# Loading the relative-bias table head by head in the prompt attention stage, and the pool engine's waits for it

A Trainium2 kernel in raw Bass, reviewed for correctness before it was run.

## The reference

~~~python
import math
import jax
import jax.numpy as jnp
from jax import lax
import numpy as np
D_MODEL = 1024
BATCH = 1
SEQ = 512
DEPTH = 2
DEC_BATCH = 8
DEC_SEQ = 4
PAST_LEN = 512
PAGE_SIZE = 128
NSA_HEADS = 8
NSA_GROUPS = 2
NSA_HPG = NSA_HEADS // NSA_GROUPS
NSA_DH = 64
NSA_WIDTH = NSA_HEADS * NSA_DH
NSA_SCALE = NSA_DH ** -0.5
CMP_LEN = 32
CMP_STRIDE = 16
CMP_RATIO = CMP_LEN // CMP_STRIDE
CMP_HID = 128
SEL_LEN = 64
SEL_TOP = 16
WINDOW = 512
SEL_QBLOCK = 64
WIN_QBLOCK = 128
HG_HEADS = 4
HG_DK = 128
HG_DV = 128
HG_WIDTH = HG_HEADS * HG_DV
HG_CHUNK = 64
REL_BUCKETS = 32
REL_MAX_DIST = 128
D_FF = 2816
N_ADA = 9
EPS = 1e-6
IN_SIZES = (NSA_WIDTH, 6 * NSA_GROUPS * NSA_DH, 3 * NSA_HEADS, HG_HEADS * HG_DK, HG_HEADS * HG_DK, HG_WIDTH, HG_WIDTH, D_MODEL, D_MODEL)
D_IN = NSA_WIDTH + 6 * NSA_GROUPS * NSA_DH + 3 * NSA_HEADS + 2 * HG_HEADS * HG_DK + 2 * HG_WIDTH + 2 * D_MODEL
kernel_name = 'nsa_hgrn2_macaron_adaln_step'
def rmsnorm(x, g):
    xf = x.astype(jnp.float32)
    y = xf * lax.rsqrt(jnp.mean(xf * xf, axis=-1, keepdims=True) + EPS)
    return (y * g.astype(jnp.float32)).astype(x.dtype)
def modulate(x, shift, scale):
    return x * (1 + scale) + shift
def swiglu(x, w_in, w_out):
    a, b = jnp.split(x @ w_in, 2, axis=-1)
    return (jax.nn.silu(a) * b) @ w_out
def rel_bucket(dist):
    n = jnp.maximum(dist, 0)
    exact = REL_BUCKETS // 2
    large = exact + (jnp.log(jnp.maximum(n, 1).astype(jnp.float32) / exact)
                     / math.log(REL_MAX_DIST / exact) * (REL_BUCKETS - exact)).astype(jnp.int32)
    return jnp.where(n < exact, n, jnp.minimum(large, REL_BUCKETS - 1))
def masked_softmax(logits, mask):
    logits = jnp.where(mask, logits, -jnp.inf)
    m = jnp.max(logits, axis=-1, keepdims=True)
    m = jnp.where(jnp.isfinite(m), m, 0.0)
    e = jnp.exp(logits - m)
    s = jnp.sum(e, axis=-1, keepdims=True)
    return e / jnp.where(s > 0, s, 1.0)
def gqa_probs(q, k, mask, bias):
    B, Lq = q.shape[:2]
    qg = q.reshape(B, Lq, NSA_GROUPS, NSA_HPG, NSA_DH)
    logits = jnp.einsum('bqgrd,bkgd->bgrqk', qg, k, preferred_element_type=jnp.float32) * NSA_SCALE
    logits = logits + bias.reshape(NSA_GROUPS, NSA_HPG, Lq, -1).astype(jnp.float32)
    return masked_softmax(logits, mask)
def gqa_apply(p, v):
    B, _, _, Lq, _ = p.shape
    o = jnp.einsum('bgrqk,bkgd->bqgrd', p.astype(v.dtype), v)
    return o.reshape(B, Lq, NSA_HEADS, NSA_DH)
def compress(kv, w1, b1, w2, b2, n_cmp):
    B = kv.shape[0]
    n_sub = n_cmp + CMP_RATIO - 1
    sub = kv[:, :n_sub * CMP_STRIDE].reshape(B, n_sub, CMP_STRIDE, NSA_GROUPS, NSA_DH)
    h = b1
    for r in range(CMP_RATIO):
        h = h + jnp.einsum('bnjgd,jde->bnge', sub[:, r:r + n_cmp], w1[r])
    return jnp.einsum('bnge,ed->bngd', jax.nn.silu(h), w2) + b2
def block_overlap(n_cmp, n_sel):
    c0 = np.arange(n_cmp) * CMP_STRIDE
    s0 = np.arange(n_sel) * SEL_LEN
    return ((c0[:, None] <= s0[None] + SEL_LEN - 1) & (c0[:, None] + CMP_LEN - 1 >= s0[None])).astype(np.float32)
def sel_attend(q, idx, q_pos, ksb, vsb, table_g):
    B, Lq = q.shape[:2]
    n = idx.shape[-1]
    pick = jax.vmap(jax.vmap(lambda blocks, i: blocks[i]))
    kg = pick(ksb, idx).reshape(B, NSA_GROUPS, Lq, n * SEL_LEN, NSA_DH)
    vg = pick(vsb, idx).reshape(B, NSA_GROUPS, Lq, n * SEL_LEN, NSA_DH)
    kpos = (idx[..., None] * SEL_LEN + jnp.arange(SEL_LEN)).reshape(B, NSA_GROUPS, Lq, n * SEL_LEN)
    dist = q_pos[:, None] - kpos
    bias = table_g[jnp.arange(NSA_GROUPS)[None, :, None, None], rel_bucket(dist)]
    qg = q.reshape(B, Lq, NSA_GROUPS, NSA_HPG, NSA_DH)
    logits = jnp.einsum('bqgrd,bgqkd->bgrqk', qg, kg, preferred_element_type=jnp.float32) * NSA_SCALE
    logits = logits + jnp.moveaxis(bias, -1, 2).astype(jnp.float32)
    p = masked_softmax(logits, (dist >= 0)[:, :, None])
    o = jnp.einsum('bgrqk,bgqkd->bqgrd', p.astype(vg.dtype), vg)
    return o.reshape(B, Lq, NSA_HEADS, NSA_DH)
def nsa_mixer(q, kv_new, gates, past_kv, win_buf, w1, b1, w2, b2, rel_table):
    B, L = q.shape[:2]
    q_pos0 = 0 if past_kv is None else past_kv.shape[1]
    q_pos = q_pos0 + jnp.arange(L)
    full = kv_new[:, :, :4] if past_kv is None else jnp.concatenate([past_kv, kv_new[:, :, :4]], axis=1)
    T = full.shape[1]
    n_cmp = (T - CMP_LEN) // CMP_STRIDE + 1
    k_cmp = compress(full[:, :, 0], w1[0], b1[0], w2[0], b2[0], n_cmp)
    v_cmp = compress(full[:, :, 1], w1[1], b1[1], w2[1], b2[1], n_cmp)
    dist_c = q_pos[:, None] - (jnp.arange(n_cmp) * CMP_STRIDE + (CMP_LEN - 1))[None, :]
    p_cmp = gqa_probs(q, k_cmp, dist_c >= 0, jnp.moveaxis(rel_table[rel_bucket(dist_c)], -1, 0))
    o_cmp = gqa_apply(p_cmp, v_cmp)
    n_sel = -(-T // SEL_LEN)
    overlap = jnp.asarray(block_overlap(n_cmp, n_sel), dtype=p_cmp.dtype)
    score = jnp.einsum('bgrqc,cs->bgqs', p_cmp, overlap)
    blk = jnp.arange(n_sel)[None, :]
    cur = (q_pos // SEL_LEN)[:, None]
    forced = (blk == 0) | (blk == cur) | (blk == cur - 1)
    score = jnp.where(forced, jnp.inf, jnp.where(blk <= cur, score, -jnp.inf))
    _, idx = lax.top_k(score, min(SEL_TOP, n_sel))
    pad = n_sel * SEL_LEN - T
    def to_blocks(a):
        a = jnp.pad(a, ((0, 0), (0, pad), (0, 0), (0, 0)))
        return a.reshape(B, n_sel, SEL_LEN, NSA_GROUPS, NSA_DH).transpose(0, 3, 1, 2, 4)
    ksb, vsb = to_blocks(full[:, :, 2]), to_blocks(full[:, :, 3])
    table_g = rel_table.reshape(REL_BUCKETS, NSA_GROUPS, NSA_HPG).transpose(1, 0, 2)
    if L > SEL_QBLOCK and L % SEL_QBLOCK == 0:
        nb = L // SEL_QBLOCK
        qs = q.reshape(B, nb, SEL_QBLOCK, NSA_HEADS, NSA_DH).transpose(1, 0, 2, 3, 4)
        ids = idx.reshape(B, NSA_GROUPS, nb, SEL_QBLOCK, -1).transpose(2, 0, 1, 3, 4)
        ps = q_pos.reshape(nb, SEL_QBLOCK)
        def sel_block(args):
            qb, ib, pb = args
            return sel_attend(qb, ib, pb, ksb, vsb, table_g)
        o_sel = lax.map(sel_block, (qs, ids, ps)).transpose(1, 0, 2, 3, 4).reshape(B, L, NSA_HEADS, NSA_DH)
    else:
        o_sel = sel_attend(q, idx, q_pos, ksb, vsb, table_g)
    if win_buf is None:
        nb = L // WIN_QBLOCK
        kw_len = WIN_QBLOCK + WINDOW
        rows = (jnp.arange(nb) * WIN_QBLOCK)[:, None] + jnp.arange(kw_len)[None, :]
        kpos = rows - WINDOW
        wkv = jnp.pad(kv_new[:, :, 4:], ((0, 0), (WINDOW, 0), (0, 0), (0, 0), (0, 0)))[:, rows]
        dist = q_pos.reshape(nb, WIN_QBLOCK)[:, :, None] - kpos[:, None, :]
        mask = (dist >= 0) & (dist < WINDOW) & (kpos[:, None, :] >= 0)
        bias = jnp.moveaxis(rel_table[rel_bucket(dist)], -1, 1)
        qb = q.reshape(B, nb, WIN_QBLOCK, NSA_HEADS, NSA_DH)
        band = jax.vmap(lambda qq, kk, vv, mm, bb: gqa_apply(gqa_probs(qq, kk, mm, bb), vv),
                        in_axes=(1, 1, 1, 0, 0), out_axes=1)
        o_win = band(qb, wkv[:, :, :, 0], wkv[:, :, :, 1], mask, bias).reshape(B, L, NSA_HEADS, NSA_DH)
        new_win = kv_new[:, -min(WINDOW, L):, 4:]
    else:
        wkv = jnp.concatenate([win_buf, kv_new[:, :, 4:]], axis=1)
        kpos = q_pos0 - win_buf.shape[1] + jnp.arange(wkv.shape[1])
        dist = q_pos[:, None] - kpos[None, :]
        mask = (dist >= 0) & (dist < WINDOW)
        p_win = gqa_probs(q, wkv[:, :, 0], mask, jnp.moveaxis(rel_table[rel_bucket(dist)], -1, 0))
        o_win = gqa_apply(p_win, wkv[:, :, 1])
        new_win = wkv[:, -win_buf.shape[1]:]
    o = gates[:, :, 0, :, None] * o_cmp + gates[:, :, 1, :, None] * o_sel + gates[:, :, 2, :, None] * o_win
    return o.reshape(B, L, NSA_WIDTH), new_win
def hgrn_scan(q, k, v, logf, s0):
    B, L, H, _ = q.shape
    DV = v.shape[-1]
    C = math.gcd(L, HG_CHUNK)
    nc = L // C
    def chunks(a):
        return a.astype(jnp.float32).reshape(B, nc, C, H, a.shape[-1]).transpose(1, 0, 3, 2, 4)
    causal = jnp.tril(jnp.ones((C, C), dtype=bool))[:, :, None]
    def step(s, inp):
        qc, kc, vc, lc = inp
        b = jnp.cumsum(lc, axis=2)
        decay = jnp.exp(jnp.where(causal, b[:, :, :, None, :] - b[:, :, None, :, :], -jnp.inf))
        a = jnp.einsum('bhtk,bhsk,bhtsk->bhts', qc, kc, decay)
        o = jnp.einsum('bhtk,bhkv->bhtv', qc * jnp.exp(b), s) + jnp.einsum('bhts,bhsv->bhtv', a, vc)
        b_last = b[:, :, -1:, :]
        s = jnp.exp(b_last[:, :, 0, :, None]) * s + jnp.einsum('bhsk,bhsv->bhkv', kc * jnp.exp(b_last - b), vc)
        return s, o
    s, o = lax.scan(step, s0.astype(jnp.float32), (chunks(q), chunks(k), chunks(v), chunks(logf)))
    return o.transpose(1, 0, 3, 2, 4).reshape(B, L, H, DV), s
def hgrn2_mixer(q_raw, f_raw, i_raw, g_raw, lb, s0, gain):
    B, L = q_raw.shape[:2]
    q = jax.nn.silu(q_raw.reshape(B, L, HG_HEADS, HG_DK))
    fz = f_raw.reshape(B, L, HG_HEADS, HG_DK).astype(jnp.float32)
    logf = jnp.log(lb + (1 - lb) * jax.nn.sigmoid(fz))
    k = (1 - lb) * jax.nn.sigmoid(-fz)
    o, s = hgrn_scan(q, k, i_raw.reshape(B, L, HG_HEADS, HG_DV), logf, s0)
    o = rmsnorm(o.astype(q_raw.dtype), gain) * jax.nn.silu(g_raw.reshape(B, L, HG_HEADS, HG_DV))
    return o.reshape(B, L, HG_WIDTH), s
def setup_inputs(seed: int = 0) -> dict:
    key = jax.random.key(seed)
    ks = jax.random.split(key, 25)
    f32 = jnp.float32
    def nrm(k, shape, scale):
        return jax.random.normal(k, shape, f32) * scale
    n_pages = PAST_LEN // PAGE_SIZE
    n_used = DEC_BATCH * n_pages
    n_pool = n_used + (n_used + 3) // 4
    page_table = jax.random.permutation(ks[0], n_pool)[:n_used].reshape(DEC_BATCH, n_pages).astype(jnp.int32)
    w_buf = min(WINDOW, PAST_LEN)
    return {
        'x_prompt': nrm(ks[1], (BATCH, SEQ, D_MODEL), 1.0),
        'x_sample': nrm(ks[2], (DEC_BATCH, DEC_SEQ, D_MODEL), 1.0),
        'cache_nsa_kv': nrm(ks[3], (DEPTH, n_pool, PAGE_SIZE, 4, NSA_GROUPS, NSA_DH), 1.0),
        'state_win_kv': nrm(ks[4], (DEPTH, DEC_BATCH, w_buf, 2, NSA_GROUPS, NSA_DH), 1.0),
        'state_hgrn': nrm(ks[5], (DEPTH, DEC_BATCH, HG_HEADS, HG_DK, HG_DV), 0.5),
        'page_table': page_table,
        'c_prompt': nrm(ks[6], (BATCH, D_MODEL), 1.0),
        'c_sample': nrm(ks[7], (DEC_BATCH, D_MODEL), 1.0),
        'norm_g': 1.0 + nrm(ks[8], (DEPTH, 3, D_MODEL), 0.02),
        'ada_w': nrm(ks[9], (DEPTH, D_MODEL, N_ADA * D_MODEL), 0.5 * D_MODEL ** -0.5),
        'ada_b': nrm(ks[10], (DEPTH, N_ADA * D_MODEL), 0.02),
        'ffn_w_in': nrm(ks[11], (DEPTH, 2, D_MODEL, 2 * D_FF), D_MODEL ** -0.5),
        'ffn_w_out': nrm(ks[12], (DEPTH, 2, D_FF, D_MODEL), D_FF ** -0.5),
        'w_in': nrm(ks[13], (DEPTH, D_MODEL, D_IN), D_MODEL ** -0.5),
        'cmp_w1': nrm(ks[14], (DEPTH, 2, CMP_RATIO, CMP_STRIDE, NSA_DH, CMP_HID), (CMP_LEN * NSA_DH) ** -0.5),
        'cmp_b1': nrm(ks[15], (DEPTH, 2, CMP_HID), 0.02),
        'cmp_w2': nrm(ks[16], (DEPTH, 2, CMP_HID, NSA_DH), CMP_HID ** -0.5),
        'cmp_b2': nrm(ks[17], (DEPTH, 2, NSA_DH), 0.02),
        'rel_table': nrm(ks[18], (REL_BUCKETS, NSA_HEADS), 0.5),
        'hgrn_lb_logits': nrm(ks[19], (DEPTH, HG_HEADS * HG_DK), 1.0),
        'hgrn_norm_g': 1.0 + nrm(ks[20], (DEPTH, HG_DV), 0.02),
        'w_branch_nsa': nrm(ks[21], (DEPTH, NSA_WIDTH, D_MODEL), NSA_WIDTH ** -0.5),
        'w_branch_hgrn': nrm(ks[22], (DEPTH, HG_WIDTH, D_MODEL), HG_WIDTH ** -0.5),
        'w_out': nrm(ks[23], (DEPTH, D_MODEL, D_MODEL), D_MODEL ** -0.5),
        'final_g': 1.0 + nrm(ks[24], (D_MODEL,), 0.02),
    }
def reference(x_prompt, x_sample, cache_nsa_kv, state_win_kv, state_hgrn, page_table,
              c_prompt, c_sample, norm_g, ada_w, ada_b, ffn_w_in, ffn_w_out, w_in,
              cmp_w1, cmp_b1, cmp_w2, cmp_b2, rel_table, hgrn_lb_logits, hgrn_norm_g,
              w_branch_nsa, w_branch_hgrn, w_out, final_g):
    lb = jnp.cumsum(jax.nn.softmax(hgrn_lb_logits.astype(jnp.float32), axis=0), axis=0)
    lb = (lb - lb[:1]).reshape(DEPTH, HG_HEADS, HG_DK)
    splits = [int(s) for s in np.cumsum(IN_SIZES)[:-1]]
    def trunk(x, c, past_fn):
        B, L, _ = x.shape
        kv_rows, win_bufs, hg_states = [], [], []
        for l in range(DEPTH):
            past_kv, win_buf, s0 = past_fn(l)
            mods = (jax.nn.silu(c) @ ada_w[l] + ada_b[l]).reshape(B, N_ADA, 1, D_MODEL)
            shift, scale, gate = mods[:, 0::3], mods[:, 1::3], mods[:, 2::3]
            n = modulate(rmsnorm(x, norm_g[l, 0]), shift[:, 0], scale[:, 0])
            x = x + 0.5 * gate[:, 0] * swiglu(n, ffn_w_in[l, 0], ffn_w_out[l, 0])
            n = modulate(rmsnorm(x, norm_g[l, 1]), shift[:, 1], scale[:, 1])
            qa, kva, ga, qb, fb, ib, gb, ma, mb = jnp.split(n @ w_in[l], splits, axis=-1)
            kv_new = kva.reshape(B, L, 6, NSA_GROUPS, NSA_DH)
            o_a, new_win = nsa_mixer(qa.reshape(B, L, NSA_HEADS, NSA_DH), kv_new,
                                     jax.nn.sigmoid(ga.reshape(B, L, 3, NSA_HEADS)), past_kv, win_buf,
                                     cmp_w1[l], cmp_b1[l], cmp_w2[l], cmp_b2[l], rel_table)
            o_b, s_new = hgrn2_mixer(qb, fb, ib, gb, lb[l], s0, hgrn_norm_g[l])
            merged = jax.nn.sigmoid(ma) * (o_a @ w_branch_nsa[l]) + jax.nn.sigmoid(mb) * (o_b @ w_branch_hgrn[l])
            x = x + gate[:, 1] * (merged @ w_out[l])
            n = modulate(rmsnorm(x, norm_g[l, 2]), shift[:, 2], scale[:, 2])
            x = x + 0.5 * gate[:, 2] * swiglu(n, ffn_w_in[l, 1], ffn_w_out[l, 1])
            kv_rows.append(kv_new[:, :, :4])
            win_bufs.append(new_win)
            hg_states.append(s_new)
        return rmsnorm(x, final_g), jnp.stack(kv_rows), jnp.stack(win_bufs), jnp.stack(hg_states)
    n_seq, n_pages = page_table.shape
    def prompt_past(l):
        return None, None, jnp.zeros((x_prompt.shape[0], HG_HEADS, HG_DK, HG_DV), jnp.float32)
    def sample_past(l):
        past = cache_nsa_kv[l][page_table].reshape(n_seq, n_pages * PAGE_SIZE, 4, NSA_GROUPS, NSA_DH)
        return past, state_win_kv[l], state_hgrn[l]
    y_prompt, kv_p, win_p, hg_p = trunk(x_prompt, c_prompt, prompt_past)
    y_sample, kv_s, win_s, hg_s = trunk(x_sample, c_sample, sample_past)
    return (y_prompt, y_sample, kv_p, kv_s, win_p, win_s, hg_p, hg_s)
_drawn_inputs = setup_inputs
def setup_inputs(seed=0):
    import zlib
    import numpy as np
    out = dict(_drawn_inputs(seed))
    spreads = {}
    factors = {'cache_nsa_kv': 2.777,
     'norm_g': 2.896,
     'cmp_b1': 48.447,
     'cmp_b2': 49.258,
     'rel_table': 3.831,
     'hgrn_norm_g': 8.0,
     'final_g': 8.129}
    for name, (base, spread) in spreads.items():
        noise = np.random.default_rng([zlib.crc32(name.encode()), seed]).standard_normal(out[name].shape)
        drawn = base * np.exp(spread * noise) if base else spread * noise
        out[name] = jnp.asarray(drawn.astype(out[name].dtype))
    for name, factor in factors.items():
        out[name] = (out[name] * factor).astype(out[name].dtype)
    return out
~~~

## The kernel before

This version passed the check below.

Parts that the change does not touch are left out, as marked.

~~~python
from contextlib import ExitStack, contextmanager
import math
import numpy as np
import concourse.bass as bass
from concourse import mybir
F32, F32R, I32, U32 = mybir.dt.float32, mybir.dt.float32r, mybir.dt.int32, mybir.dt.uint32
ALU, ACT = mybir.AluOpType, mybir.ActivationFunctionType
P = 128
D, DEPTH, D_FF = 1024, 2, 2816
SEQ, NB, NI, PAST, PAGE = 512, 8, 4, 512, 128
NSMP = NB * NI
T = SEQ + NSMP
HALF = T // 2
DC = D // P
NSEQ = 1 + NB
HEADS, GROUPS, R, DH = 8, 2, 4, 64
HG = 4
NKV = 6
CMP_STRIDE = 16
NPAGE = PAST // PAGE
NCMP = (PAST - 32) // 16 + 1
NSUB = NCMP + 1
BUCKETS, MAXDIST = 32, 128
EPS = 1e-6
NEG = -1e30
FLOOR = -1e29
FFN_PARTS = (12, 10)
KMAX = max(FFN_PARTS)
PIECES = 3
TOKT = [(t * P, P) for t in range(SEQ // P)] + [(SEQ, NSMP)]
LEVELS = [64, 32, 16, 8, 4, 2, 1, 0]
Q0, KV0, HQ0, HF0, HI0, HO0, GATE0 = 0, 4, 10, 14, 18, 22, 26
NPC = 27
NPOOL = NB * PAST // PAGE * 5 // 4
C_KV, C_GATE = 512, 1280
C_HG = C_GATE + 3 * HEADS
C_MA = C_HG + 4 * 512
C_MB = C_MA + D
# ... lines 39 to 87 left out
def strided(ap, *dims):
    return bass.AP(ap.tensor, ap.offset, [list(ap.ap[0])] + [list(d) for d in dims])
@contextmanager
def stage(nc, *names):
    with ExitStack() as ctx:
        sems = [ctx.enter_context(nc.semaphore(f"{n}_{nc.next_id()}")) for n in names]
# ... lines 94 to 97 left out
class Weights:
    NAMES = ("raw_full0", "raw_full1", "hi_done", "lo_done", "mm_done")
    def __init__(self, nc, ctx, sems, k):
        self.raw_full, (self.hi_done, self.lo_done, self.mm_done) = sems[0:2], sems[2:5]
        sb = lambda n, dt: ctx.enter_context(nc.sbuf_tensor(f"{n}_{nc.next_id()}", [P, k, P], dt))
# ... lines 103 to 203 left out
class NormSems:
    NAMES = ("sq_done", "st_done", "sd_done", "rs_done", "xr_done", "sm_done", "sa_done", "af_done", "nh_done",
# ... lines 206 to 214 left out
def trunk(nc, a, o):
    ctx = ExitStack()
    with ctx:
        def sb(name, shape, dt=F32, at=ctx):
            return at.enter_context(nc.sbuf_tensor(f"{name}_{nc.next_id()}", shape, dt))
        def ps(name, banks, at):
            return at.enter_context(nc.psum_tensor(f"{name}_{nc.next_id()}", [P, banks, 512], F32))
        rv_dram = nc.dram_tensor("rel_rev", (HEADS, P, 640), F32, kind="Internal").ap()
        gate_dram = nc.dram_tensor("gate_rows", (NB, 3 * HEADS, NI), F32, kind="Internal").ap()
        n_dram = nc.dram_tensor("n_parts", (2, P, DC * T), F32, kind="Internal").ap()
# ... lines 225 to 240 left out
        with stage(nc, "loaded", "set_done", "dve_done", "tr_done", "ev_done", "sil_done", "la_done",
# ... lines 242 to 252 left out
            newc = sb("newc", [33, 16, 2 * NSMP], at=st)
            table = sb("table", [33, HEADS], at=st)
            la = sb("la", [33, NI, P], at=st)
            lj = sb("lj", [33, 16, P], at=st)
            revs = sb("revs", [HEADS, 640], at=st)
            sm = sb("sm", [P, 6, HG], at=st)
            pt = [ps(f"pt{i}", 1, st) for i in range(2)]
# ... lines 260 to 270 left out
            def _(sp):
# ... lines 272 to 295 left out
                sp.wait_ge(rev_ev, 2)
                sp.dma_start(rv_dram, strided(revs[:, :], [0, P], [1, 640])).then_inc(rev_out, 16)
                sp.wait_ge(rev_out, 16)
                sp.wait_ge(loaded, 16 * (n_loads + DEPTH))
            @block.vector
            def _(dve):
# ... lines 302 to 308 left out
                for i in range(NI):
                    dve.tensor_copy(strided(la[:, i, i:], [32, 4], [NI, HEADS]),
                                    strided(table[:, :], [0, 4], [1, HEADS])).then_inc(la_done, 1)
                    dve.tensor_copy(strided(lj[:, i, i:], [NI * P + 32, 4], [NI, HEADS]),
                                    strided(table[:, :], [0, 4], [1, HEADS])).then_inc(la_done, 1)
                for n, (kind, c) in enumerate(jobs):
                    dve.wait_ge(tr_done, n + 1)
# ... lines 316 to 348 left out
                for h in range(2):
                    dve.tensor_copy(revs[:, 320 * h:320 * h + 320], pr[0:HEADS, h, 0:320]).then_inc(rev_ev, 1)
                dve.wait_ge(bi_done, 1)
                dve.tensor_copy(bias_old[:, :, :], pb[:, 0:2, :])
# ... lines 353 to 355 left out
            def _(act):
# ... lines 357 to 359 left out
                act.activation(strided(sm[:, 3:5, :], [1, 8]), strided(sm[:, 1:3, :], [1, 8]), ACT.Exp).then_inc(lbe_done, 1)
            @block.tensor
            def _(pe):
                pe.wait_ge(loaded, 16 * (n_loads + DEPTH))
# ... lines 364 to 383 left out
                for h in range(2):
                    mm = pe.matmul(pr[0:HEADS, h, 0:320], table[:, :], rev[:, 320 * h:320 * h + 320], start=True, stop=True)
                mm.then_inc(rev_done, 1)
                pe.wait_ge(la_done, 2 * NI)
# ... lines 388 to 395 left out
        def ada_stage(l):
            NP = 4
            LO = 32
            with stage(nc, "full0", "full1", "full2", "full3", "c_done", "hi_done", "lo_done", "mm_done", "md_done",
# ... lines 400 to 422 left out
                def _(act):
# ... lines 424 to 446 left out
                    evacuate(8, 1)
                @block.tensor
                def _(pe):
                    pe.sem_inc(mm_done, NP)
# ... lines 451 to 538 left out
        def ffn_stage(l, which, w3):
            names = Weights.NAMES + NormSems.NAMES + ("silu_done", "prod_done", "gh_done", "gl_done", "res_done", "x_done")
            with stage(nc, *names) as sems, ExitStack() as st:
# ... lines 542 to 589 left out
                def _(dve):
# ... lines 591 to 596 left out
                    for c0, (n, u0, j0, uo, k_after) in enumerate(parts):
# ... lines 598 to 620 left out
                        peeled(dve, DC // 2, 1, chunks)
                @block.tensor
                def _(pe):
                    wt.credit_tensor(pe)
# ... lines 625 to 645 left out
        def final_stage():
            with stage(nc, *NormSems.NAMES, "tr_done", "ya_done", "out_done") as sems, ExitStack() as st:
# ... lines 648 to 670 left out
                def _(dve):
# ... lines 672 to 677 left out
                    for n in range(10):
# ... lines 679 to 681 left out
                        dve.tensor_copy(y[0:r, t, h * 512:(h + 1) * 512], pt[n % 2][0:r, 0, :]).then_inc(ya_done, 1)
                @block.tensor
                def _(pe):
                    norm_tensor(pe, s, sq, pst, ones)
# ... lines 686 to 694 left out
        def proj_stage(l, pj, cn):
            names = Weights.NAMES + NormSems.NAMES + ("ev_done", "n_out", "cn_in")
            with stage(nc, *names) as sems, ExitStack() as st:
# ... lines 698 to 706 left out
                UQ, UK, UH, UG = 0, R // 2, (R + NKV) // 2, (R + NKV) // 2 + 8
# ... lines 708 to 737 left out
                def _(dve):
# ... lines 739 to 754 left out
                    evacuate(UG, 0, GATE0, 1.0)
                @block.tensor
                def _(pe):
                    wt.credit_tensor(pe)
# ... lines 759 to 771 left out
        def rows_stage(l, pj, kvn, gn, kct, vcn, cn):
            NM = CMP_STRIDE // 2
            with stage(nc, "sig_done", "rt_done", "va_done", "sc_done", "out_done", "gate_out", "rows0", "rows1", "rows2",
# ... lines 775 to 788 left out
                def _(sp):
                    sp.wait_ge(sig_done, 1)
                    sp.dma_start(gate_dram.rearrange("b g i -> g b i"), pj[0:3 * HEADS, GATE0, SEQ:T].rearrange("g (b i) -> g b i", i=NI)).then_inc(gate_out, 16)
                    for b in range(4, NB):
                        sp.wait_ge(tr_done, 2 * (b - 3))
# ... lines 794 to 804 left out
                def gather(engine, g, done):
                    rows = slice(g * DH, (g + 1) * DH)
                    for s in (NSEQ - 1, *range(NB)):
                        for kv in range(2):
# ... lines 809 to 819 left out
                            ins.then_inc(done, 1)
                @block.tensor
                def _(pe):
                    pe.wait_ge(sig_done, 1)
# ... lines 824 to 856 left out
                        pe.wait_ge(silu_done, q + 1)
                        if q >= 2:
                            pe.wait_ge(oe_done, q - 1)
                        if kv == 0:
                            mm = pe.matmul(po[q % 2][g * DH:(g + 1) * DH, 0, 0:NSEQ * NCMP], w2[:, 0, :], sh[:, q % 2, :],
                                           start=True, stop=True)
                        else:
                            for b in range(NSEQ):
                                mm = pe.matmul(po[q % 2][0:NCMP, b // NB, (b % NB) * DH:(b % NB) * DH + DH],
                                               sh[:, q % 2, b * NCMP:(b + 1) * NCMP], w2[:, 1, :], start=True, stop=True)
                        mm.then_inc(o_done, 1)
                    pe.wait_ge(w_in, 16 * 6)
                    pe.wait_ge(va_done, 5)
                    pe.wait_ge(sc_done, 5)
                    pe.wait_ge(ca_done, 2 * NSEQ)
                    hidden(0)
                    pe.wait_ge(cb_done, 2 * NSEQ)
                    hidden(1)
                    output(0)
                    hidden(2)
                    output(1)
                    hidden(3)
                    output(2)
                    output(3)
                @block.vector
                def _(dve):
                    for t, (t0, r) in enumerate(TOKT):
                        dve.wait_ge(rt_done, t + 1)
                        dve.tensor_copy(kvn[0:r, t, 0:512], pa[t % 2][0:r, 0, :]).then_inc(va_done, 1)
                    gather(dve, 1, cb_done)
                    for q in range(4):
                        kv, g = divmod(q, 2)
                        dve.wait_ge(o_done, q + 1)
                        if kv == 0:
                            src = po[q % 2][g * DH:(g + 1) * DH, 0, 0:NSEQ * NCMP]
                            b2 = vecs[g * DH:(g + 1) * DH, bass.ds(60 + l * 2, 1)]
                            dve.tensor_scalar(kct[g * DH:(g + 1) * DH, :], src, b2, None, ALU.add).then_inc(oe_done, 1)
                        else:
                            row = b2row[0:NCMP, bass.ds(l, 1), :]
                            dve.tensor_tensor(vcn[:, 0:NB, g * DH:(g + 1) * DH],
                                              po[q % 2][0:NCMP, 0, :].rearrange("p (b d) -> p b d", d=DH),
                                              strided(row, [0, NB], [1, DH]), ALU.add)
                            dve.tensor_tensor(vcn[:, NB, g * DH:(g + 1) * DH], po[q % 2][0:NCMP, 1, 0:DH], row[:, 0, :],
                                              ALU.add).then_inc(oe_done, 1)
                @block.scalar
                def _(act):
                    gate = pj[0:24, GATE0, :]
                    act.activation(gate, gate, ACT.Sigmoid).then_inc(sig_done, 1)
                    for kv in range(2):
                        for j in range(2):
                            act.dma_start(w1[j * DH:(j + 1) * DH, kv, :, :, :],
                                          a["cmp_w1"][l, kv, :, j::2].rearrange("r m d e -> d r m e")).then_inc(w_in, 16)
                        act.dma_start(w2[:, kv, :], a["cmp_w2"][l, kv]).then_inc(w_in, 16)
                    for t, (t0, r) in enumerate(TOKT):
                        act.wait_ge(rt_done, t + 1)
                        act.activation(kvn[0:r, t, 512:768], pb[t % 2][0:r, 0, 0:256], ACT.Copy).then_inc(sc_done, 1)
                        if t < 4:
                            act.activation(gn[0:r, t, :], pb[t % 2][0:r, 0, 256:280], ACT.Copy)
                    gather(act, 0, ca_done)
                    for q in range(4):
                        act.wait_ge(x_done, q + 1)
                        if q >= 2:
                            act.wait_ge(o_done, q - 1)
                        act.activation(sh[:, q % 2, :], ph[q % 2][:, 0, 0:NSEQ * NCMP], ACT.Silu,
                                       bias=vecs[:, bass.ds(56 + l * 2 + q // 2, 1)]).then_inc(silu_done, 1)
        def load_sequence(sp, l, b, kv, done):
            for n in range(NPAGE):
                page = sp.value_load(pages[0:1, NPAGE * b + n:NPAGE * b + n + 1], min_val=0, max_val=NPOOL - 1)
                src = a["cache_nsa_kv"][l][bass.ds(page, 1)].rearrange("o (p t) k g d -> (o p) t (k g d)", t=4)
                sp.dma_start(kv[32 * n:32 * n + 32, b % 4, 0, :, :], src[:, :, 2 * P:4 * P]).then_inc(done, 16)
            sp.dma_start(kv[:, b % 4, 1, :, :], a["state_win_kv"][l, b].rearrange("(p t) k g d -> p t (k g d)", t=4)).then_inc(done, 16)
        def attention_stage(l, pj, kvn, gn, kct, vcn, oa, kv):
            NU = 8
            with stage(nc, "kv_in", "q_done", "tz_in", "s_done", "max_done", "neg_done", "exp_done", "w_done", "p_done", "t_done", "pt_act",
                       "pt_dve", "pv_done", "o_done") as (kv_in, q_done, tz_in, s_done, max_done, neg_done, exp_done, w_done, p_done,
                                                          t_done, pt_act, pt_dve, pv_done, o_done), ExitStack() as st:
                tz = sb("tz", [P, HEADS, SEQ], at=st)
                qs = sb("qs", [P, 2, P], at=st)
                bs = sb("bs", [P, 2, SEQ], at=st)
                sc = sb("sc", [P, 4, 2 * SEQ + 32], at=st)
                pT = sb("pT", [P, 2, 2 * SEQ + P], at=st)
                mx = sb("mx", [P, 4, 3], at=st)
                start = sb("start", [P, 2], at=st)
                begun = sb("begun", [P, 2], at=st)
                neg = sb("neg", [P, 4, 3], at=st)
                rsum = sb("rsum", [P, 4, 3], at=st)
                wgt = sb("wgt", [P, 4, 3], at=st)
                ps_sel, ps_win, ps_cmp, pt_sel, pt_win, pt_cmp = (ps(n, 1, st) for n in ("ss", "sw", "sc", "ts", "tw", "tc"))
                po = [ps(f"po{i}", 1, st) for i in range(2)]
                block = st.enter_context(nc.Block())
                def unit(k):
                    g, qi = divmod(k % NU, 4)
                    return g, qi, P * (qi + 1), 7 + 8 * qi
                @block.sync
                def _(sp):
                    sp.dma_start(tz[:, :, :], bass.AP(rv_dram.tensor, rv_dram.offset + P - 1, [[639, P], [640 * P, HEADS], [1, SEQ]])).then_inc(tz_in, 16)
                    for b in range(NB // 2):
                        load_sequence(sp, l, b, kv, kv_in)
                    sp.wait_ge(kv_in, 80 * (NB // 2))
                @block.tensor
                def _(pe):
                    def scores(r, k):
                        g, qi, w, nc_ = unit(k)
                        rows = slice(g * DH, (g + 1) * DH)
                        q = qs[rows, k % 2, :]
                        pe.wait_ge(q_done, 2 * (NU * r + k) + 1)
                        pe.wait_ge(max_done, 3 * (NU * r + k) + 3)
                        pe.matmul(ps_cmp[:, 0, 0:nc_], q, kct[rows, NB * NCMP:NB * NCMP + nc_], start=True, stop=True)
                        pe.matmul(ps_sel[:, 0, 0:w], q, pj[rows, KV0 + 2, 0:w], start=True, stop=True)
                        pe.matmul(ps_win[:, 0, 0:w], q, pj[rows, KV0 + 4, 0:w], start=True, stop=True).then_inc(s_done, 1)
                    def turn(r, k):
                        g, qi, w, nc_ = unit(k)
                        u = NU * r + k
                        pe.wait_ge(p_done, 3 * u + 3)
                        pe.wait_ge(pt_act, u + 1)
                        pe.wait_ge(pt_dve, 2 * u + 2)
                        pe.transpose(pt_cmp[0:nc_, 0, 0:P], sc[:, k % 4, 2 * SEQ:2 * SEQ + nc_], ident[:, :])
                        for half, out in ((0, pt_sel), (1, pt_win)):
                            for t in range(qi + 1):
                                mm = pe.transpose(out[:, 0, t * P:(t + 1) * P], sc[:, k % 4, half * SEQ + t * P:half * SEQ + (t + 1) * P], ident[:, :])
                        mm.then_inc(t_done, 1)
                    def values(r, k):
                        g, qi, w, nc_ = unit(k)
                        u = NU * r + k
                        pe.wait_ge(pt_act, u + 2)
                        pe.wait_ge(pt_dve, 2 * u + 4)
                        pe.wait_ge(o_done, u + 1)
                        out = po[k % 2][g * DH:(g + 1) * DH, 0, 0:P]
                        pe.matmul(out, vcn[0:nc_, NB, g * DH:(g + 1) * DH], pT[0:nc_, k % 2, 2 * SEQ:], start=True, stop=False)
                        for half, col in ((0, 3 * P), (1, 5 * P)):
                            for t in range(qi + 1):
                                mm = pe.matmul(out, kvn[:, t, col + g * DH:col + (g + 1) * DH], pT[:, k % 2, half * SEQ + t * P:half * SEQ + (t + 1) * P],
                                               start=False, stop=(half == 1 and t == qi))
                        mm.then_inc(pv_done, 1)
                    def head(r, last):
                        for k in range(NU):
                            if k + 2 < NU or not last:
                                scores(r, k + 2)
                            if k >= 1:
                                values(r, k - 1)
                            turn(r, k)
                        values(r, NU - 1)
                    scores(0, 0)
                    scores(0, 1)
                    peeled(pe, R, 1, head)
                @block.vector
                def _(dve):
                    dve.sem_inc(max_done, 3)
                    dve.sem_inc(pt_dve, 2)
                    dve.sem_inc(w_done, 6)
                    def maxima(r, k):
                        g, qi, w, nc_ = unit(k)
                        u = NU * r + k
                        i = k % 4
                        dve.wait_ge(q_done, 2 * u + 2)
                        dve.wait_ge(s_done, u + 1)
                        dve.wait_ge(t_done, u + 1)
                        dve.memset(start[:, k % 2:k % 2 + 1], 0.0)
                        for n, (dst, src, b, lo, width) in enumerate((
                                (2 * SEQ, ps_cmp, bs[:, k % 2, 31:w:16], 2, nc_),
                                (0, ps_sel, bs[:, k % 2, 0:w], 0, w),
                                (SEQ, ps_win, bs[:, k % 2, 0:w], 1, w))):
                            dve.tensor_tensor_reduce(sc[:, i, dst:dst + width], src[:, 0, 0:width], b, 1.0, 3 * FLOOR, ALU.add,
                                                     ALU.max, mx[:, i, lo:lo + 1]).then_inc(max_done, 1)
                        dve.wait_ge(max_done, 3 * u + 6)
                        dve.tensor_scalar(neg[:, i, :], mx[:, i, :], FLOOR, -1.0, ALU.max, ALU.mult).then_inc(neg_done, 1)
                    def weigh(r, k):
                        g, qi, w, nc_ = unit(k)
                        u = NU * r + k
                        i = k % 4
                        dve.wait_ge(exp_done, 3 * u + 3)
                        dve.tensor_scalar(wgt[:, i, :], rsum[:, i, :], 1e-30, None, ALU.max).then_inc(w_done, 1)
                        dve.wait_ge(w_done, 3 * u + 7)
                        dve.reciprocal(wgt[:, i, :], wgt[:, i, :]).then_inc(w_done, 1)
                        dve.wait_ge(w_done, 3 * u + 8)
                        gate = gn[:, qi, bass.ds(r + g * R, 17)]
                        dve.tensor_tensor(wgt[:, i, :], wgt[:, i, :], strided(gate, [HEADS, 3]), ALU.mult).then_inc(w_done, 1)
                        dve.wait_ge(w_done, 3 * u + 9)
                        for dst, br, width in ((2 * SEQ, 0, nc_), (0, 1, w), (SEQ, 2, w)):
                            v = sc[:, i, dst:dst + width]
                            dve.tensor_scalar(v, v, wgt[:, i, br:br + 1], None, ALU.mult).then_inc(p_done, 1)
                    def copy_turned(r, k):
                        g, qi, w, nc_ = unit(k)
                        u = NU * r + k
                        dve.wait_ge(t_done, u + 5)
                        dve.wait_ge(pv_done, u + 1)
                        dve.tensor_copy(pT[0:nc_, k % 2, 2 * SEQ:], pt_cmp[0:nc_, 0, 0:P]).then_inc(pt_dve, 1)
                        dve.tensor_copy(pT[:, k % 2, SEQ:SEQ + w], pt_win[:, 0, 0:w]).then_inc(pt_dve, 1)
                    def head(r, last):
                        for k in range(NU):
                            weigh(r, k)
                            if k + 2 < NU or not last:
                                maxima(r, k + 2)
                            copy_turned(r, k)
                    maxima(0, 0)
                    maxima(0, 1)
                    peeled(dve, R, 1, head)
                @block.scalar
                def _(act):
                    act.sem_inc(pt_act, 1)
                    act.sem_inc(o_done, 2)
                    def exps(r, k):
                        g, qi, w, nc_ = unit(k)
                        u = NU * r + k
                        i = k % 4
                        act.wait_ge(neg_done, u + 1)
                        act.wait_ge(w_done, 3 * u + 1)
                        for dst, n, br, width in ((2 * SEQ, 2, 0, nc_), (0, 0, 1, w), (SEQ, 1, 2, w)):
                            v = sc[:, i, dst:dst + width]
                            act.activation(v, v, ACT.Exp, bias=neg[:, i, n:n + 1], accum_out=rsum[:, i, br:br + 1]).then_inc(exp_done, 1)
                    def copy_turned(r, k):
                        g, qi, w, nc_ = unit(k)
                        u = NU * r + k
                        act.wait_ge(t_done, u + 5)
                        act.wait_ge(pv_done, u + 1)
                        act.activation(pT[:, k % 2, 0:w], pt_sel[:, 0, 0:w], ACT.Copy).then_inc(pt_act, 1)
                    def outputs(r, k):
                        g, qi, w, nc_ = unit(k)
                        u = NU * r + k
                        rows = slice(g * DH, (g + 1) * DH)
                        act.wait_ge(pv_done, u + 3)
                        act.activation(oa[rows, bass.ds(r, 1), qi * P:(qi + 1) * P], po[k % 2][rows, 0, 0:P].unsqueeze(1),
                                       ACT.Copy).then_inc(o_done, 1)
                    def head(r, last):
                        for k in range(NU):
                            if k + 1 < NU or not last:
                                exps(r, k + 1)
                            if k >= 1:
                                outputs(r, k - 1)
                            copy_turned(r, k)
                        outputs(r, NU - 1)
                    exps(0, 0)
                    peeled(act, R, 1, head)
                @block.gpsimd
                def _(pool):
                    pool.sem_inc(t_done, 4)
                    pool.sem_inc(pv_done, 2)
                    pool.wait_ge(tz_in, 16)
                    with pool.Fori(0, R) as r:
                        for k in range(NU):
                            g, qi, w, nc_ = unit(k)
                            pool.wait_ge(max_done, 3 * (NU * r + k) + 1)
                            pool.tensor_tensor(begun[:, k % 2:k % 2 + 1], ones[:, 0:1], ones[:, 0:1], ALU.mult)
                            pool.tensor_copy(qs[:, k % 2, :].unsqueeze(1), pj[:, bass.ds(r, 1), qi * P:(qi + 1) * P]).then_inc(q_done, 1)
                            pool.tensor_copy(bs[:, k % 2, 0:w].unsqueeze(1), tz[:, bass.ds(r + g * R, 1), SEQ - w:SEQ]).then_inc(q_done, 1)
        def sample_stage(l, pj, kvn, kct, vcn, oa, kv):
            with stage(nc, "in0", "in1", "in2", "in3", "gs_in", "win_out", "qbd_done", "kt_done", "ka_done", "kb_done",
                       "s_done", "sa_done", "mx_done", "neg_done", "exp_done", "w_done", "p_done", "t_done", "ta_done",
                       "tb_done", "pv_done", "sq_done") as (
                    in0, in1, in2, in3, gs_in, win_out, qbd_done, kt_done, ka_done, kb_done, s_done, sa_done, mx_done,
                    neg_done, exp_done, w_done, p_done, t_done, ta_done, tb_done, pv_done, sq_done), ExitStack() as st:
                rows_in = [in0, in1, in2, in3]
                kT = sb("kT", [P, 2, 2, PAST], at=st)
                qbd = sb("qbd", [P, NB, GROUPS, R, NI], at=st)
                gs = sb("gs", [P, 2, 3], at=st)
                sc = [sb("sc", [P, 2, PAST + NSMP], at=st), pj[:, Q0:Q0 + 2, :]]
                scc = sb("scc", [P, 2, 32], at=st)
                pT = sb("pT", [P, 2, 5, P], at=st)
                pTc = sb("pTc", [32, P], at=st)
                mx = sb("mx", [P, 2, 5], at=st)
                m3 = sb("m3", [P, 2, 3], at=st)
                rsum = sb("rsum", [P, 2, 3], at=st)
                wgt = sb("wgt", [P, 2, 3], at=st)
                pk = [ps(f"pk{i}", 1, st) for i in range(2)]
                pss = [ps(f"pss{i}", 1, st) for i in range(2)]
                psn = ps("psn", 1, st)
                ptn = ps("ptn", 1, st)
                po = [ps(f"po{i}", 1, st) for i in range(2)]
                block = st.enter_context(nc.Block())
                probs = [(scc[:, half, 0:NCMP], sc[half][:, 0, :], sc[half][:, 1, :]) for half in range(2)]
                def write_window(sp, b):
                    sp.dma_start(o["win_s"][l, b, 0:PAST - NI].rearrange("(p t) k g d -> p t (k g d)", t=4),
                                 kv[b // 4][1:P, b % 4, 1, :, :]).then_inc(win_out, 16)
                @block.sync
                def _(sp):
                    for b in range(4, NB):
                        load_sequence(sp, l, b, kv[1], rows_in[b % 4])
                        if b == 4:
                            for n in range(NB):
                                sp.dma_start(gs[32 * (n % 4):32 * (n % 4) + 32, n // 4, :],
                                             gate_dram[n].rearrange("(r h) i -> (h i) r", r=3),
                                             allow_slow_non_contiguous=True).then_inc(gs_in, 16)
                    for b in range(NB):
                        if b >= 4:
                            sp.wait_ge(rows_in[b % 4], 80)
                        write_window(sp, b)
                    sp.wait_ge(win_out, 16 * NB)
                @block.tensor
                def _(pe):
                    def turn_keys(b):
                        half, j = divmod(b, 4)
                        if half:
                            pe.wait_ge(rows_in[j], 80)
                        for br in range(2):
                            for t in range(4):
                                mm = pe.transpose(pk[br][:, 0, t * P:(t + 1) * P], kv[half][:, j, br, t, 0:P], ident[:, :])
                        mm.then_inc(kt_done, 1)
                    turn_keys(0)
                    pe.wait_ge(qbd_done, 2)
                    for half in range(2):
                        for j in range(4):
                            b = 4 * half + j
                            pe.wait_ge(ka_done, b + 1)
                            pe.wait_ge(kb_done, b + 1)
                            if b + 1 < NB:
                                turn_keys(b + 1)
                            if half and j == 0:
                                pe.wait_ge(sa_done, 5)
                            rows = slice(32 * j, 32 * j + 32)
                            q = qbd[:, b, :, :, :]
                            for br in range(2):
                                pe.matmul(pss[br][rows, 0, :], q, kT[:, b % 2, br, :], start=True, stop=True)
                            if j == 3:
                                q4 = qbd[:, 4 * half:4 * half + 4, :, :, :].rearrange("p b g r i -> p (b g r i)")
                                for br in range(2):
                                    pe.matmul(psn[:, 0, br * NSMP:(br + 1) * NSMP], q4, pj[:, KV0 + 2 + 2 * br, SEQ:T], start=True, stop=True)
                            mm = pe.matmul(psn[rows, 0, 64:64 + NCMP], q, kct[:, b * NCMP:(b + 1) * NCMP], start=True, stop=True)
                            mm.then_inc(s_done, 1)
                    for half in range(2):
                        pe.wait_ge(p_done, 3 * (half + 1))
                        if half:
                            pe.wait_ge(ta_done, 1)
                            pe.wait_ge(tb_done, 1)
                        for br in range(2):
                            for t in range(4):
                                pe.transpose(pk[br][:, 0, t * P:(t + 1) * P], sc[half][:, br, t * P:(t + 1) * P], ident[:, :])
                        for br in range(2):
                            pe.transpose(ptn[0:NSMP, 0, br * P:(br + 1) * P], sc[half][:, br, PAST:PAST + NSMP], ident[:, :])
                        mm = pe.transpose(ptn[0:NCMP, 0, 2 * P:3 * P], scc[:, half, 0:NCMP], ident[:, :])
                        mm.then_inc(t_done, 1)
                        pe.wait_ge(ta_done, half + 1)
                        pe.wait_ge(tb_done, half + 1)
                        pe.matmul(po[half][:, 0, 0:P], kvn[0:NSMP, 4, 3 * P:4 * P], pT[0:NSMP, 0, 4, :], start=True, stop=False)
                        for j in range(4):
                            b = 4 * half + j
                            cols = slice(32 * j, 32 * j + 32)
                            out = po[half][:, 0, cols]
# ... lines 1194 to 1279 left out
        def hgrn_stage(l, pj, ob, nhi, nlo):
            NL = len(LEVELS) - 1
            W = HG * T
            with stage(nc, "sin", "mask_in", "sig_done", "aff_done", "ln_done", "set_done", "b_done", "d_done", "e_done",
# ... lines 1284 to 1307 left out
                SPREAD = (0, 1, 5, 6, 7)
# ... lines 1309 to 1311 left out
                ORDER = (NL, *range(NL))
# ... lines 1313 to 1368 left out
                @block.gpsimd
                def _(pool):
                    def differences(n):
                        size, hd, bd, td = halves(n)
                        d = dd[n % 2]
                        last = strided(bc[:, 0, size - 1:], hd, bd, [0, size])
                        if n >= 2:
                            pool.wait_ge(g_done, 2 * n - 2)
                        pool.tensor_tensor(strided(d, hd, bd, td), last, strided(bc[:, :, :], hd, bd, td), ALU.subtract).then_inc(d_done, 1)
                        pool.tensor_tensor(strided(d[:, 0, size:], hd, bd, td), strided(bc[:, 0, size:], hd, bd, td), last, ALU.subtract).then_inc(d_done, 1)
                    pool.wait_ge(b_done, HG)
                    for n in range(NL):
                        differences(n)
                @block.vector
                def _(dve):
# ... lines 1384 to 1473 left out
                    dve.scalar_tensor_tensor(ob[:, :, :], ob[:, :, :], vecs[:, bass.ds(72 + l, 1)], g, ALU.mult, ALU.mult)
                @block.tensor
                def _(pe):
                    def turn_inputs(first, end):
# ... lines 1478 to 1561 left out
        def merge_stage(l, oa, ob, nhi, nlo):
            names = Weights.NAMES + ("oh_done", "ol_done", "sg_done", "ta_done", "m_done", "mh_done", "ml_done", "x_done", "res_done")
            with stage(nc, *names) as sems, ExitStack() as st:
# ... lines 1565 to 1574 left out
                UO = 3 * DC // 2
# ... lines 1576 to 1615 left out
                def _(dve):
# ... lines 1617 to 1646 left out
                    peeled(dve, DC // 2, 1, chunks)
                @block.tensor
                def _(pe):
                    wt.credit_tensor(pe)
# ... lines 1651 to 1672 left out
        def mixer(l):
            with ExitStack() as outer:
                oa = sb("oa", [P, R, T], at=outer)
                ob = sb("ob", [P, HG, T], at=outer)
                with ExitStack() as inner:
                    pj = sb("pj", [P, NPC, T], at=inner)
                    early = ExitStack()
                    cn = [early.enter_context(nc.sbuf_tensor(f"cn{i}_{nc.next_id()}", [P, NPAGE, 2, P], F32, side="right"))
# ... lines 1681 to 1693 left out
                    nhi, nlo = (outer.enter_context(nc.sbuf_tensor(f"{n}_{nc.next_id()}", [P, DC, T], F32R, side="right"))
# ... lines 1695 to 1703 left out
_INS = ["x_prompt", "x_sample", "cache_nsa_kv", "state_win_kv", "state_hgrn", "page_table", "c_prompt", "c_sample",
        "norm_g", "ada_w", "ada_b", "ffn_w_in", "ffn_w_out", "w_in", "cmp_w1", "cmp_b1", "cmp_w2", "cmp_b2",
        "rel_table", "hgrn_lb_logits", "hgrn_norm_g", "w_branch_nsa", "w_branch_hgrn", "w_out", "final_g"]
_OUTS = {
# ... lines 1708 to 1711 left out
def kernel(**inputs):
# ... lines 1713 to 1717 left out
    a = {n[3:]: nc.dram_tensor(n, v.shape, mybir.dt.from_np(v.dtype), kind="ExternalInput").ap()
         for n, v in arrays.items()}
    o = {n: nc.dram_tensor(f"out_{n}", shape, F32, kind="ExternalOutput").ap() for n, shape in _OUTS.items()}
# ... lines 1721 to 1724 left out
~~~

## The change

The prompt attention stage used to load the whole Toeplitz bias table `tz` in one DMA, and the pool engine could not stage any unit until all eight heads were in. The change issues one DMA per head, in the order in which the loop over `r` and the two groups consumes them. The pool engine then waits, at the first unit of each group, only for the heads consumed so far. The first scores can start after one head's load, and the remaining loads overlap with attention work.

~~~diff
--- before.py
+++ after.py
@@ -948,9 +948,12 @@
                     g, qi = divmod(k % NU, 4)
                     return g, qi, P * (qi + 1), 7 + 8 * qi
                 @block.sync
                 def _(sp):
-                    sp.dma_start(tz[:, :, :], bass.AP(rv_dram.tensor, rv_dram.offset + P - 1, [[639, P], [640 * P, HEADS], [1, SEQ]])).then_inc(tz_in, 16)
+                    for n in range(HEADS):
+                        h = n // 2 + n % 2 * R
+                        sp.dma_start(tz[:, h, :], bass.AP(rv_dram.tensor, rv_dram.offset + 640 * P * h + P - 1,
+                                                          [[639, P], [1, SEQ]])).then_inc(tz_in, 16)
                     for b in range(NB // 2):
                         load_sequence(sp, l, b, kv, kv_in)
                     sp.wait_ge(kv_in, 80 * (NB // 2))
                 @block.tensor
@@ -1090,12 +1093,13 @@
                 @block.gpsimd
                 def _(pool):
                     pool.sem_inc(t_done, 4)
                     pool.sem_inc(pv_done, 2)
-                    pool.wait_ge(tz_in, 16)
                     with pool.Fori(0, R) as r:
                         for k in range(NU):
                             g, qi, w, nc_ = unit(k)
+                            if qi == 0:
+                                pool.wait_ge(tz_in, 32 * r + 16 * (g + 1))
                             pool.wait_ge(max_done, 3 * (NU * r + k) + 1)
                             pool.tensor_tensor(begun[:, k % 2:k % 2 + 1], ones[:, 0:1], ones[:, 0:1], ALU.mult)
                             pool.tensor_copy(qs[:, k % 2, :].unsqueeze(1), pj[:, bass.ds(r, 1), qi * P:(qi + 1) * P]).then_inc(q_done, 1)
                             pool.tensor_copy(bs[:, k % 2, 0:w].unsqueeze(1), tz[:, bass.ds(r + g * R, 1), SEQ - w:SEQ]).then_inc(q_done, 1)
~~~

## The check

The check is the build for the chip, then a run in the instruction-level simulator with its race detector on. The run must end, and the outputs must be finite and agree with the reference within bounds. The ways it can end:

A. it passes
B. a data race: two accesses to the same memory (SBUF, PSUM or DRAM) that nothing orders, a PSUM bank conflict among them
C. a semaphore race: a wait that different increments can meet, or an increment or clear that is not ordered with a wait and can change what the wait sees
D. deadlock or hang: instructions wait on each other for ever, whether the build finds the cycle, the simulator stops, or the run times out
E. NaN or inf turns up in an output or on the way
F. wrong values: finite, but they differ from the reference by more than the check allows
G. a read of memory that was never written or still holds another tile's data, or an access out of bounds
H. the build refuses the kernel: no space, an operand or instruction that the hardware rules do not allow, or a check of the builder such as low-precision accumulation
I. the chip stops the program with an error

## The review, before the run

**Order of heads.** `h = n // 2 + n % 2 * R` gives 0, 4, 1, 5, 2, 6, 3, 7. The reader takes `tz[:, bass.ds(r + g * R, 1), ...]`, so (r, g) = (0,0), (0,1), (1,0) and so on consume heads 0, 4, 1, 5, ... The k-th consumer matches the k-th load.

**Addresses.** The old pattern was `[[639, P], [640 * P, HEADS], [1, SEQ]]` from `P - 1`. The new one folds the head step into the offset `640 * P * h + P - 1`. The bytes are the same, and the largest index per head is 127 + 127·639 + 511 = 81791, inside 128·640 = 81920. Each destination `tz[:, h, :]` is [128, 512] and the eight are disjoint.

**Counts.** Eight DMAs at 16 each total 128. The waits `32 * r + 16 * (g + 1)` are 16, 32, 48, 64, 80, 96, 112, 128. `qi == 0` holds at k = 0 and k = 4, so there are two waits per trip and eight in all. Nothing waits above 128, so no hang arises here. The last wait covers every increment before the stage ends. Register-valued waits already exist on this engine (`3 * (NU * r + k) + 1`).

**Table source.** `rv_dram` is written in the setup stage, which waits for `rev_out`. That is unchanged.

**Other buffers.** `qs` and `bs` keep their `max_done` guard, and `begun` is untouched. `sc`, `pT`, the PSUM banks and all credits are as before. `kv_in` is still waited on only at its full total, 80 · 4 = 320.

**What the partial waits prove.** This is the place that deserves the least trust. SP issues the eight loads back to back with no wait between them, and all of them increment the single semaphore `tz_in`. The first pool wait is `tz_in >= 16`. It is meant to mean "head 0 has landed", but it only means that 16 increments from any of the eight loads have arrived.

The Trainium skill's "DMA: Bandwidth & Descriptors" page states that a DMA's 16 is made of separate increments from engines that finish independently. It also says that two in-flight DMAs sharing a semaphore can satisfy a wait before the earlier one has fully landed. For example, twelve engines done with head 0 plus four already done with head 4 make 16 while part of head 0 is stale. The same holds for 32, 48 and every step up to 112. Only 128 is unambiguous. Issue order on the SP queue does not close this, because completion is not FIFO per issuing engine.

The old code had one DMA and one wait for its whole count, so it was safe. The rest of the kernel avoids partial waits on loads that are in flight together. The sample stage gives in-flight sequences their own `in0` to `in3`, and the weights use `raw_full0` and `raw_full1`. Shared DMA semaphores (`kv_in`, `w_in`, `win_out`) are waited on only at their totals. Here no earlier wait separates load n from load n+1, so different increments can meet each of the first seven waits.

The consequence for memory is that `tensor_copy` into `bs` reads a `tz` head whose DMA write is not strictly ordered before it. A race detector could therefore report a data race on `tz` instead. The wait itself is the earlier point, and it is ambiguous even before any byte is read. If the detector treats loads on one queue as completing in order, the version passes, since the order and counts are otherwise exact.

**Numerics, space, legality.** No arithmetic, tile size or operand shape on a compute engine changes. Values would be right if the loads landed in order.

Chances: A 0.12, B 0.09, C 0.75, D 0.01, E 0.005, F 0.01, G 0.01, H 0.005, I 0.

Forecast: C

## The result

The version failed with a semaphore race.

~~~text
SemaphoreRace: Pool (I-13166) waits for semaphore $183 tz_in_5380 >= 16, which can be met by SP (I-5414) (incremented it to 16) and also by SP (I-5420) (incremented it to 112): on hardware the wait may pass after either.
~~~

## The repair

A later version passed the same check. Against the failing version:

~~~diff
--- before.py
+++ after.py
@@ -921,20 +921,20 @@
                                        bias=vecs[:, bass.ds(56 + l * 2 + q // 2, 1)]).then_inc(silu_done, 1)
         def load_sequence(sp, l, b, kv, done):
             for n in range(NPAGE):
                 page = sp.value_load(pages[0:1, NPAGE * b + n:NPAGE * b + n + 1], min_val=0, max_val=NPOOL - 1)
                 src = a["cache_nsa_kv"][l][bass.ds(page, 1)].rearrange("o (p t) k g d -> (o p) t (k g d)", t=4)
                 sp.dma_start(kv[32 * n:32 * n + 32, b % 4, 0, :, :], src[:, :, 2 * P:4 * P]).then_inc(done, 16)
             sp.dma_start(kv[:, b % 4, 1, :, :], a["state_win_kv"][l, b].rearrange("(p t) k g d -> p t (k g d)", t=4)).then_inc(done, 16)
         def attention_stage(l, pj, kvn, gn, kct, vcn, oa, kv):
             NU = 8
-            with stage(nc, "kv_in", "q_done", "tz_in", "s_done", "max_done", "neg_done", "exp_done", "w_done", "p_done", "t_done", "pt_act",
-                       "pt_dve", "pv_done", "o_done") as (kv_in, q_done, tz_in, s_done, max_done, neg_done, exp_done, w_done, p_done,
+            with stage(nc, "kv_in", "q_done", "tz_first", "tz_in", "s_done", "max_done", "neg_done", "exp_done", "w_done", "p_done", "t_done", "pt_act",
+                       "pt_dve", "pv_done", "o_done") as (kv_in, q_done, tz_first, tz_in, s_done, max_done, neg_done, exp_done, w_done, p_done,
                                                           t_done, pt_act, pt_dve, pv_done, o_done), ExitStack() as st:
                 tz = sb("tz", [P, HEADS, SEQ], at=st)
                 qs = sb("qs", [P, 2, P], at=st)
                 bs = sb("bs", [P, 2, SEQ], at=st)
                 sc = sb("sc", [P, 4, 2 * SEQ + 32], at=st)
                 pT = sb("pT", [P, 2, 2 * SEQ + P], at=st)
                 mx = sb("mx", [P, 4, 3], at=st)
                 start = sb("start", [P, 2], at=st)
                 begun = sb("begun", [P, 2], at=st)
@@ -946,19 +946,19 @@
                 block = st.enter_context(nc.Block())
                 def unit(k):
                     g, qi = divmod(k % NU, 4)
                     return g, qi, P * (qi + 1), 7 + 8 * qi
                 @block.sync
                 def _(sp):
                     for n in range(HEADS):
                         h = n // 2 + n % 2 * R
                         sp.dma_start(tz[:, h, :], bass.AP(rv_dram.tensor, rv_dram.offset + 640 * P * h + P - 1,
-                                                          [[639, P], [1, SEQ]])).then_inc(tz_in, 16)
+                                                          [[639, P], [1, SEQ]])).then_inc(tz_in if n >= 2 else tz_first, 16)
                     for b in range(NB // 2):
                         load_sequence(sp, l, b, kv, kv_in)
                     sp.wait_ge(kv_in, 80 * (NB // 2))
                 @block.tensor
                 def _(pe):
                     def scores(r, k):
                         g, qi, w, nc_ = unit(k)
                         rows = slice(g * DH, (g + 1) * DH)
                         q = qs[rows, k % 2, :]
@@ -1088,23 +1088,24 @@
                                 outputs(r, k - 1)
                             copy_turned(r, k)
                         outputs(r, NU - 1)
                     exps(0, 0)
                     peeled(act, R, 1, head)
                 @block.gpsimd
                 def _(pool):
                     pool.sem_inc(t_done, 4)
                     pool.sem_inc(pv_done, 2)
+                    pool.wait_ge(tz_first, 32)
                     with pool.Fori(0, R) as r:
                         for k in range(NU):
+                            if k == NU - 1:
+                                pool.wait_ge(tz_in, 16 * (HEADS - 2))
                             g, qi, w, nc_ = unit(k)
-                            if qi == 0:
-                                pool.wait_ge(tz_in, 32 * r + 16 * (g + 1))
                             pool.wait_ge(max_done, 3 * (NU * r + k) + 1)
                             pool.tensor_tensor(begun[:, k % 2:k % 2 + 1], ones[:, 0:1], ones[:, 0:1], ALU.mult)
                             pool.tensor_copy(qs[:, k % 2, :].unsqueeze(1), pj[:, bass.ds(r, 1), qi * P:(qi + 1) * P]).then_inc(q_done, 1)
                             pool.tensor_copy(bs[:, k % 2, 0:w].unsqueeze(1), tz[:, bass.ds(r + g * R, 1), SEQ - w:SEQ]).then_inc(q_done, 1)
         def sample_stage(l, pj, kvn, kct, vcn, oa, kv):
             with stage(nc, "in0", "in1", "in2", "in3", "gs_in", "win_out", "qbd_done", "kt_done", "ka_done", "kb_done",
                        "s_done", "sa_done", "mx_done", "neg_done", "exp_done", "w_done", "p_done", "t_done", "ta_done",
                        "tb_done", "pv_done", "sq_done") as (
                     in0, in1, in2, in3, gs_in, win_out, qbd_done, kt_done, ka_done, kb_done, s_done, sa_done, mx_done,
~~~

## Which parts matter

Each of these was run through the same check:

- only the part of the repair at lines 930 to 931 (from `with stage(nc, "kv_in", "q_done", "tz_in", "s_done", "max_done", "neg_`) of the failing version: failed with a semaphore race, as before
- the repair without its part at lines 955 to 955 (from `[[639, P], [1, SEQ]])).then_inc(tz_in, 16)`) of the failing version: deadlocked ("DeadlockException: Deadlock detected! / simulate(): machine quiescent with 5 timeline(s) still parked — deadlock: /   core 0 I-5737: parked on SemWait { wait: SyncWait { sync_type: semaphore, id: 182, ant_name: Some("q_done_5379"), wait_mode: sem_ge_imm, wait_value: Some(1), wait_reg: None }, receive_overhead_ns: 12 }")
- the repair without its part at lines 1097 to 1101 (from `with pool.Fori(0, R) as r:`) of the failing version: failed with a semaphore race, as before

## Why

**The fault.** The change replaces one table load by eight. SP issues them with no wait between them, and every one ends in `.then_inc(tz_in, 16)`. Pool then waits at intermediate counts of that one semaphore: `pool.wait_ge(tz_in, 32 * r + 16 * (g + 1))`.

The wait at 16 is meant to say that load n = 0 (head 0) has landed. What it tests is that 16 has been added to `tz_in`, by any load. Nothing makes a later load wait until this wait has passed, so several increments can meet it.

**The message.** A value of 16 needs 32·r + 16·(g+1) = 16, so r = 0 and g = 0. That is the wait before unit k = 0 of the first trip.

The tool names two SP increments that can meet it, one that took the semaphore to 16 and one that took it to 112. At 16 per load, 112 is the seventh increment in the simulator's order, long after the one intended. If some engines' increments of later loads arrive before all of head 0's, the wait can pass with part of head 0 still missing.

The waits at 32 to 112 have the same form. Only 128, the total, requires all eight loads.

The version before had one increment of 16 and one wait for 16, so only that DMA could meet it.

**What the repair does.**
- `.then_inc(tz_in if n >= 2 else tz_first, 16)` puts loads n = 0 and 1 (heads 0 and 4) on `tz_first`, which totals 32. The other six go on `tz_in`, which totals 96.
- `pool.wait_ge(tz_first, 32)` before the loop needs both of the first loads. Trip r = 0 reads `tz` only at heads 0 and 4.
- `pool.wait_ge(tz_in, 16 * (HEADS - 2))` waits for 96 at k = 7. On trip 0 it comes before trip 1 reads heads 1 and 5. On later trips it is already met.

Both `tz` waits are now for the whole of their semaphores, so no part of a group's loads can satisfy its wait. This is a cure: every head that Pool copies is behind a wait that includes its load.

**What the partial runs decide.**
- The new name in `with stage(...)` alone fails as before. It only declares the semaphore.
- Without the split of increments, the run deadlocks. In code order, `pool.wait_ge(tz_first, 32)` stands before Pool's loop, whose copies increment `q_done`. Nothing increments `tz_first`, so Pool never reaches them. The instruction shown is parked on `q_done` for 1, the value that `scores(0, 0)` waits for, so it waits for Pool's first copy.
- Without the new Pool waits, the old intermediate waits remain and the semaphore race stays. Splitting the increments does not remove it by itself.

The split and the total waits are therefore both needed in this repair. The head order, the offset `640 * P * h + P - 1` and the per-head destination `tz[:, h, :]` are unchanged by it and have nothing to do with the fault.

**Not settled.** A smaller repair would keep the eight loads on `tz_in` and wait once for 128 before the loop, giving up the early start (not run). One semaphore per head would keep the finest overlap, but the trips of `pool.Fori(0, R)` would probably have to be written out, since each would wait on different semaphores (not run). The message does not say why it names the increment to 112 rather than another late one. The check stopped at the semaphore race, so no run shows whether a data race on `tz` would also be reported.

## On a chip

It can do harm on a chip. The "DMA: Bandwidth & Descriptors" page of the Trainium skill says that a DMA's 16 is counted up by engines that finish independently, and that two in-flight DMAs on one semaphore can pass a wait early; it reports stale partitions seen on trn2 in such a case. Here Pool could copy a partly stale head of `tz` into `bs` and give wrong scores; how often this kernel would lose that race is not shown.

## The review in hindsight

The review forecast C and named the wait that the tool reported. The deciding step was asking what the wait proves instead of stopping at matching totals: "it only means that 16 increments from any of the eight loads have arrived."

It had already found that the head order, addresses and counts fit exactly, which would have supported a pass. It then checked for anything that separates one load from the next, found "no earlier wait separates load n from load n+1", and saw that "Only 128 is unambiguous."

It also weighed a data race on `tz` and put the semaphore wait first, as the tool did. No real flaw shows in the argument.

## What to carry to other kernels

When one DMA is split into several so that a consumer can start early, look at every wait below the semaphore's total. If the loads are in flight together on one semaphore, an intermediate count does not say which of them landed, even when one engine issued them in order. Give each group that is waited for separately its own semaphore, and wait for that group's whole total. Change the increments and the waits together: here one without the other still raced or deadlocked.
